# A change to a kernel

A Trainium2 kernel in raw Bass. Each change is traced through the code before it is run; then its result is given, and at the end why.

## The inputs

From the reference program:

~~~python
D_MODEL = 1024
BATCH = 1
SEQ = 512
DEPTH = 2
N_MIXERS = 2
SB_HEADS = 16
SB_HEAD_DIM = D_MODEL // SB_HEADS
SB_BLOCK = 128
RET_HEADS = 4
RET_QK_DIM = D_MODEL // RET_HEADS
RET_V_DIM = 2 * D_MODEL // RET_HEADS
RET_CHUNK = 128
ROPE_BASE = 10000.0
MLP_HIDDEN = 4 * D_MODEL
RMS_EPS = 1e-6
GN_EPS = 1e-6
N_SB_LAYERS = (DEPTH + N_MIXERS - 1) // N_MIXERS
N_RET_LAYERS = DEPTH // N_MIXERS
F32 = jnp.float32
DEPTH_2 = 1
CHUNK = 64
EPS = 1e-6
ATT_HEADS = 8
ATT_KV_HEADS = 2
ATT_HEAD_DIM = 64
IDX_HEADS = 8
IDX_HEAD_DIM = 64
TOPK_MAX = 256
Q_BLOCK = 128
MLSTM_HEADS = 4
MLSTM_QK_DIM = 64
MLSTM_V_DIM = 128
CONV_WIDTH = 4
MIX_A = ATT_HEADS * ATT_HEAD_DIM
MIX_B = MLSTM_HEADS * MLSTM_V_DIM
D_FF = 2816
D_IN = sum(SPLIT_WIDTHS)
_drawn_inputs = setup_inputs
def setup_inputs(seed=0):
    out = dict(first_inputs(seed))
    for name, value in second_inputs(seed + 1).items():
        if name != "x":
            out[name + "_2"] = value
    return out
def setup_inputs(seed=0):
    import zlib
    import numpy as np
    out = dict(_drawn_inputs(seed))
    spreads = {}
    factors = {'ffn1_norm_2': 5.055,
     'mix_norm_2': 3.714,
     'q_norm_2': 27.159,
     'k_norm_2': 27.619,
     'idx_k_norm_2': 26.335,
     'conv_b_2': 5.229,
     'b_i_2': 200.0,
     'b_f_2': 39.256,
     'm_head_norm_2': 47.407,
     'ffn2_norm_2': 21.759}
    for name, (base, spread) in spreads.items():
        noise = np.random.default_rng([zlib.crc32(name.encode()), seed]).standard_normal(out[name].shape)
        drawn = base * np.exp(spread * noise) if base else spread * noise
        out[name] = __import__('jax').numpy.asarray(drawn.astype(out[name].dtype))
    for name, factor in factors.items():
        out[name] = (out[name] * factor).astype(out[name].dtype)
    return out
~~~

## The kernel

This version passes the check below. Parts that the changes do not touch are left out, as marked.

~~~python
from contextlib import ExitStack
import numpy as np
import concourse.bass as bass
from concourse import mybir
F32 = mybir.dt.float32
F32R = mybir.dt.float32r
ALU = mybir.AluOpType
ACT = mybir.ActivationFunctionType
AX_X = mybir.AxisListType.X
SBUF_BYTES = 224 * 1024 - 32
ARENA_BYTES = 124032
P = 128
T = 512
TB = T // P
D = 1024
DC = D // P
KC = 8
EPS = 1e-6
# ... lines 19 to 24 left out
RET_HEADS, RET_QK, RET_V = 4, 256, 512
# ... lines 26 to 39 left out
MIX_STREAM = {"G": 0, "MX": 1, "MV": 5, "MO": 9, "K": 13, "Q": 15, "V": 19, "IK": 20, "IQ": 21, "GATE": 25}
# ... lines 41 to 46 left out
RET_QKV, RET_G = 8, 4
RUN_AT, N_RUN = {}, 0
# ... lines 49 to 57 left out
def slot_of(name, c=0):
    return MIX_ORDER.index((name, c))
# ... lines 60 to 75 left out
NEG_AT = [0, P, 3 * P, 6 * P]
NORMS = [("g_mix0", None), ("g_mlp0", RUN_AT["sb_out"]), ("g_mix1", RUN_AT["ret"] - DC),
# ... lines 78 to 83 stand in the diff
    return N_FINAL * DC + 2 * c + k - N_FINAL if k in (N_FINAL, N_FFN1) else k * DC + c
AHEAD_BANK = 2
# ... lines 86 to 106 left out
def pairs(eng, first, blocks, body, step=2, peel=False):
# ... lines 108 to 119 left out
def build(nc, stream, params, tables, tables_ret, tables_mix, x_in, out):
    with ExitStack() as ctx:
        where = [(nc.sbuf_base + 63) // 64 * 64]
        def sb(name, shape, dt=F32, over=None):
            size = int(np.prod(shape[1:])) * 4
            spot = where[0] if over is None else over
            t = nc.alloc_sbuf_tensor_at(name, shape, dt, offset=spot)
            if over is None:
                where[0] += (size + 31) // 32 * 32
            return t
        def sem(name):
            return ctx.enter_context(nc.semaphore(name))
        x_hi = sb("x_hi", [P, DC, T], F32R)
        x_lo = sb("x_lo", [P, DC, T], F32R)
        w_hi = sb("w_hi", [P, 2, KC, P], F32R)
        w_lo = sb("w_lo", [P, 2, KC, P], F32R)
        arena = where[0]
        top = arena + ARENA_BYTES
        where[0] = top
        h = sb("h", [P, DC, T])
        raw = sb("raw", [P, 2, KC, P])
# ... lines 141 to 157 stand in the diff
            c = PARAMS[name][0] + i
            return prm[0:rows, c:c + 1]
        where[0] = arena
        u_hi = sb("u_hi", [P, 2, KC, T], F32R)
        u_lo = sb("u_lo", [P, 2, KC, T], F32R)
        u_act = sb("u_act", [P, T])
        u = sb("u", [P, 2, T])
        sq_new = sb("sq_new", [P, T])
        std_final = sb("std_final", [P, T])
        inv_final = sb("inv_final", [P, T])
        where[0] = arena
        x_tok = sb("x_tok", [P, TB, D])
        where[0] = arena
# ... lines 171 to 187 left out
        where[0] = arena
        y_hi = sb("y_hi", [P, 2 * DC, T], F32R)
        y_lo = sb("y_lo", [P, 2 * DC, T], F32R)
        tab_ret = sb("tab_ret", [P, 2 + RET_HEADS, T])
# ... lines 192 to 210 left out
        r_sum, r_rstd = xn[:, 0], xn[:, 1]
        v_mean = sb("v_mean", [P, 2, TB])
        where[0] = arena
# ... lines 214 to 232 left out
        where[0] = mg_at
# ... lines 234 to 242 left out
        tab_mix = sb("tab_mix", [P, 6, P])
# ... lines 244 to 267 left out
        ps = ctx.enter_context(nc.psum_tensor("ps", [P, 8, T], F32))
# ... lines 269 to 286 left out
        def sig(name):
            if name not in made:
                made[name] = sem(name)
            return made[name]
        block = ctx.enter_context(nc.Block())
        @block.sync
        def _(sp):
            def load_x(i):
                cols = slice(i * D // 4, (i + 1) * D // 4)
                sp.dma_start(x_tok[:, :, cols], x_in.rearrange("(b p) d -> p b d", p=P)[:, :, cols]).then_inc(sig(f"x_in_{i}"), 16)
            def load(n):
                sp.wait_ge(lo_done, number(n, 1))
# ... lines 299 to 301 left out
            def load_as(n, block):
                sp.wait_ge(lo_done, n + 1)
                sp.dma_start(raw[:, n % 2], stream[block].rearrange("p (k m) -> p k m", m=P)).then_inc(raw_full[n % 2], 16)
# ... lines 305 to 307 left out
            def load_keys_and_gates(n):
                sp.wait_ge(lo_done, n + 1)
                index, gate = RUN_AT["mix"] + MIX_STREAM["IK"], RUN_AT["mix"] + MIX_STREAM["G"]
                part(n, 0, index, 0, IDX_DIM).then_inc(sig("parts_in"), 16)
                part(n, 64, gate, 32, 56).then_inc(sig("parts_in"), 16)
                part(n, GATE_IW, gate, 0, IDX_HEADS).then_inc(raw_full[n % 2], 16)
            def load_both_keys(n):
                sp.wait_ge(lo_done, n + 1)
# ... lines 316 to 318 left out
            def load_halves(n, block, half):
                sp.wait_ge(lo_done, n + 1)
                cols = slice(half * KC // 2 * P, (half + 1) * KC // 2 * P)
                sp.dma_start(raw[:, n % 2].rearrange("p (a k) m -> p a (k m)", a=2),
# ... lines 323 to 326 left out
            def load_run(first, last):
# ... lines 328 to 330 left out
                pairs(sp, first, (last - first) // 2 * 2, load_two)
                if (last - first) % 2:
                    load(last - 1)
            sp.dma_start(tab[:, 0], tables[:, 0]).then_inc(sig("ident_in"), 16)
            load_x(0)
            sp.dma_start(prm[:, 0:DC], params[:, 0:DC]).then_inc(sig("gain_in"), 16)
# ... lines 337 to 341 left out
            sp.dma_start(tab[:, 1:4], tables[:, 1:4]).then_inc(sig("tables_in"), 16)
# ... lines 343 to 352 stand in the diff
                    load_keys_and_gates(RUN_AT["mix"] + s)
                elif name == "KK":
# ... lines 355 to 360 left out
            for i in range(2):
                sp.wait_ge(stored[i], 16 * DC // 2)
        @block.scalar
        def _(act):
            def split_hi(n):
# ... lines 366 to 373 left out
                nc.scalar.activation(w_hi[:, slot(n)], raw[:, slot(n)], ACT.Copy).then_inc(hi_done, 1)
# ... lines 375 to 379 left out
            def chunk(k, c):
# ... lines 381 to 385 left out
                if k == N_FFN1:
                    nc.scalar.activation(x_hi[:, c], h[:, c], ACT.Copy, scale=g_both[:, c:c + 1]).then_inc(sig("xh_done"), 1)
                    for norm, gain in ((N_FINAL, 1.0), (N_FFN1, col("g_final", c))):
                        if c >= 1:
                            act.wait_ge(sig("sum_done"), square_at(norm, c - 1) + 1)
                        nc.scalar.activation(xn[:, norm - N_FINAL], h[:, c], ACT.Square, scale=gain).then_inc(sig("sq_done"), 1)
                    return
                nc.scalar.activation(x_hi[:, c], h[:, c], ACT.Copy, scale=col(name, c)).then_inc(sig("xh_done"), 1)
# ... lines 394 to 399 stand in the diff
                    nc.scalar.activation(std_final[:], ps[:, 4], ACT.Sqrt, bias=eps[:, 0:1]).then_inc(sig("std_done"), 1)
# ... lines 401 to 410 left out
            act.wait_ge(sig("consts"), 6)
            act.wait_ge(sig("tables_in"), 32)
# ... lines 413 to 416 left out
            def q_split(p):
                act.wait_ge(bank_free[slot(3 * p)], turn(3 * p, 2))
                nc.scalar.activation(q_hi[:, p % 2], sb_q[:], ACT.Copy).then_inc(sig("qh_done"), 1)
            def k_split(p):
                act.wait_ge(bank_free[slot(3 * p + 1)], turn(3 * p + 1, 2))
                nc.scalar.activation(k_hi[:, p % 2], sb_k[:], ACT.Copy).then_inc(sig("kh_done"), 1)
# ... lines 423 to 430 left out
            def sb_sp_hi(hd):
                act.wait_ge(sig("su_done"), 2 * (hd + 1))
                nc.scalar.activation(sp_hi[:, hd % 2], z_sp[:, hd % 2], ACT.Copy).then_inc(sig("sph_done"), 1)
# ... lines 434 to 436 left out
            def sb_o_hi(p):
                act.wait_ge(sig("av_done"), p + 1)
                nc.scalar.activation(o_hi[:, p], ps[:, o_bank(p)], ACT.Copy).then_inc(sig("oh_done"), 1)
# ... lines 440 to 464 left out
            def ahead_of_norm(first, k):
                for c in range(DC - 1):
                    split_hi(first + c + 2)
# ... lines 468 to 473 stand in the diff
                nc.scalar.activation(flat(u_hi[:, group % 2, at(t, scale, plus)]), u[:, plus],
                                     ACT.Copy).then_inc(sig("uh_done"), 1)
            def mlp(first, chunks_before, norm, next_norm):
                def up(n, t, group, before):
                    for i in range(2):
                        split_hi(later(n, i + 2))
                        if t is None and i == 0 and group == 0:
                            root(norm)
# ... lines 482 to 487 left out
            def ffn(first, chunks_before, norm, next_norm):
                def up(n, t, group, before):
                    split_hi(later(n, 2))
                    if t is None and group == 0:
                        root(norm)
                        if norm == N_FFN1:
# ... lines 494 to 519 left out
            def count(t, scale, plus):
                return plus if t is None else t * scale + plus
# ... lines 522 to 526 left out
            def r_value_high(t, i):
                act.wait_ge(sig("vcen_done"), count(t, 4, 4 * i + 4))
                for b in range(0, TB, 2):
                    nc.scalar.activation(rv_hi[:, b:b + 2], r_v[:, b:b + 2], ACT.Copy).then_inc(sig("rvh_done"), 1)
            def r_weight_high(t, i):
                act.wait_ge(sig("rp_done"), count(t, 4, 4 * i + 4))
                nc.scalar.activation(rp_hi, r_p[:], ACT.Copy).then_inc(sig("rph_done"), 1)
            def r_query_high(t, i):
                act.wait_ge(sig("rot_done"), count(t, 2, 2 * i + 1))
                nc.scalar.activation(rq_hi, r_q[:], ACT.Copy).then_inc(sig("rqkh_done"), 1)
            def r_key_high(t, i):
                act.wait_ge(sig("rot_done"), count(t, 2, 2 * i + 2))
                nc.scalar.activation(rk_hi, r_k[:], ACT.Copy).then_inc(sig("rqkh_done"), 1)
            def r_square(t, i):
# ... lines 541 to 546 stand in the diff
            def r_silu(n, e):
                freed(n)
                nc.scalar.activation(r_g[:, e], r_g[:, e], ACT.Silu).then_inc(sig("rgate_done"), 1)
            def r_high(t, i):
                for e in range(4):
                    act.wait_ge(sig("ry_done"), count(t, 4, 4 * i + e + 1))
                    nc.scalar.activation(flat(y_hi[:, at(t, 4, 4 * i + e)]), r_o[:, e],
                                         ACT.Copy).then_inc(sig("yh_done"), 1)
            def r_head(n, t):
                for m in range(12):
# ... lines 557 to 561 left out
                        r_weight_high(t, 0)
                    if m == 3:
# ... lines 564 to 573 stand in the diff
            def r_last(first):
                i = RET_HEADS - 1
                for m in range(RET_G + DC):
# ... lines 577 to 581 left out
                        r_weight_high(None, i)
                    if m < RET_G:
# ... lines 584 to 590 stand in the diff
            for j in range(RET_QKV):
                split_hi(RUN_AT["ret"] + j + 2)
                if j == 0:
                    root(N_MIX1)
# ... lines 595 to 599 left out
            r_last(RUN_AT["ret_out"] - RET_G)
            ahead_of_norm(RUN_AT["ret_out"] + DC, N_MLP1)
            act.wait_ge(sig("gain_done"), 1)
            mlp(RUN_AT["mlp1"], HIDDEN // P, N_MLP1, N_FFN1)
            ffn(RUN_AT["ffn1"], 2 * HIDDEN // P, N_FFN1, N_MIX)
            n0 = RUN_AT["mix"]
            def idx_square():
                nc.scalar.activation(n_sq[:], ikg[:], ACT.Square).then_inc(sig("hsq_done"), 1)
            def key_square():
                freed(n0 + slot_of("KK"))
                act.wait_ge(sig("hms_done"), 1)
                nc.scalar.activation(n_sq[:], xn[:, 0], ACT.Square).then_inc(sig("hsq_done"), 1)
            def key_twice():
                act.wait_ge(sig("hn_done"), 4)
                nc.scalar.activation(k_n[ATT_DIM:P, 0], k_n[0:ATT_DIM, 0], ACT.Copy).then_inc(sig("kd_done"), 1)
                nc.scalar.activation(k_n[0:ATT_DIM, 1], k_n[ATT_DIM:P, 1], ACT.Copy).then_inc(sig("kd_done"), 1)
# ... lines 616 to 630 left out
            def gate_high():
                act.wait_ge(sig("grow_done"), 5)
                nc.scalar.activation(g_rows[0:ML_HEADS], g_max[:], ACT.Copy).then_inc(sig("ghi_done"), 1)
            def gate_columns():
                act.wait_ge(sig("ma_in"), 1)
                rows = ps[:, 5, 0:2 * TB * ML_HEADS].rearrange("p (a b f) -> p a b f", a=2, b=TB)
                nc.scalar.activation(m_a[:, 0], rows[:, 0], ACT.Copy).then_inc(sig("ma_done"), 1)
# ... lines 638 to 643 left out
            def values_moved(c):
                act.wait_ge(sig("vt_mix"), 1 + c)
                nc.scalar.activation(m_v[:, c, :, 0:ML_V], ps[:, 5].rearrange("p (b f) -> p b f", b=TB),
                                     ACT.Copy).then_inc(sig("vt_moved"), 1)
# ... lines 648 to 650 left out
            def head_qk(h):
                act.wait_ge(sig("mqk_done"), h + 1)
                low, high = slice(0, ML_QK), slice(ML_QK, P)
                for rows in (low, high):
                    nc.scalar.activation(m_qk[rows, 0], ps[low, 0], ACT.Copy, scale=ML_QK ** -0.5).then_inc(sig("mq_moved"), 1)
                    nc.scalar.activation(m_qk[rows, 1], ps[high, 0], ACT.Copy).then_inc(sig("mq_moved"), 1)
# ... lines 657 to 676 left out
            def out_high(h):
                act.wait_ge(sig("my_done"), h + 1)
                nc.scalar.activation(yb_hi[:, h], m_y[:], ACT.Copy).then_inc(sig("yb_hi_done"), 1)
# ... lines 680 to 688 left out
            def query_copy():
                act.wait_ge(sig("qms_done"), 1)
                act.wait_ge(sig("hn_done"), 4)
                nc.scalar.activation(q_ms, ps[:, 1], ACT.Copy).then_inc(sig("qmc_done"), 1)
# ... lines 693 to 697 left out
            def att_values():
                act.wait_ge(sig("vt_mix"), 5)
                nc.scalar.activation(a_v[:].rearrange("p b f -> p (b f)"), ps[:, 5], ACT.Copy).then_inc(sig("vt_moved"), 1)
# ... lines 701 to 708 left out
            def att_turned(u):
# ... lines 710 to 715 left out
                nc.scalar.activation(p_t[:, u % 2, :, 0:seen], ps[:, 2:4, 0:seen], ACT.Copy).then_inc(sig("pt_done"), 1)
            def att_high(tb):
                act.wait_ge(sig("apv_done"), 4 * (tb + 1))
                nc.scalar.activation(ya_hi[:, :, tb * P:(tb + 1) * P], ps[:, 4 + tb % 2].rearrange("p (c f) -> p c f", c=4),
                                     ACT.Copy).then_inc(sig("ya_hi_done"), 1)
# ... lines 721 to 726 left out
            for s in range(MIX_SLOTS + DC):
# ... lines 728 to 789 left out
                if s >= MIX_SLOTS + 4:
                    for m in (2 * (s - MIX_SLOTS - 4), 2 * (s - MIX_SLOTS - 4) + 1):
                        act.wait_ge(sig("mg_done"), m + 1)
                        nc.scalar.activation(mg_hi[:, m], gates[:, 2 * m], ACT.Copy).then_inc(sig("mg_hi_done"), 1)
            ahead_of_norm(RUN_AT["w_out"], N_FFN2)
            def out_chunk(c):
# ... lines 796 to 798 left out
                nc.scalar.activation(out_tok[:, c % 2], ps[:, c % 2], ACT.Copy).then_inc(sig("out_ready"), 1)
# ... lines 800 to 802 left out
            ffn(RUN_AT["ffn2"], 2 * HIDDEN // P + D_FF // P, N_FFN2, None)
        @block.vector
        def _(dve):
# ... lines 806 to 809 left out
            def split_lo(n):
# ... lines 811 to 813 left out
                nc.vector.tensor_tensor(w_lo[:, slot(n)], raw[:, slot(n)], w_hi[:, slot(n)].bitcast(F32),
                                        ALU.subtract).then_inc(lo_done, 1)
# ... lines 816 to 818 left out
            def count(t, scale, plus):
                return plus if t is None else t * scale + plus
            def scaled(n, dst, scale=1.0, op=ALU.mult):
# ... lines 822 to 827 stand in the diff
                nc.vector.scalar_tensor_tensor(out=x_lo[:, c], in0=h[:, c], scalar=gain,
                                               in1=x_hi[:, c].bitcast(F32), op0=ALU.mult,
                                               op1=ALU.subtract).then_inc(sig("xl_done"), 1)
# ... lines 831 to 852 left out
            dve.wait_ge(sig("tables_in"), 32)
            dve.wait_ge(sig("consts"), 6)
# ... lines 855 to 857 left out
            def q_split(p):
                dve.wait_ge(sig("qh_done"), p + 1)
                nc.vector.tensor_tensor(q_lo[:, p % 2], sb_q[:], q_hi[:, p % 2].bitcast(F32),
                                        ALU.subtract).then_inc(sig("ql_done"), 1)
            def k_split(p):
                dve.wait_ge(sig("kh_done"), p + 1)
                nc.vector.tensor_tensor(k_lo[:, p % 2], sb_k[:], k_hi[:, p % 2].bitcast(F32),
                                        ALU.subtract).then_inc(sig("kl_done"), 1)
# ... lines 866 to 870 left out
            def sb_later(hd):
                sp = z_sp[:, hd % 2]
                dve.wait_ge(sig("sp_done"), hd + 1)
                nc.vector.tensor_tensor(sp[:, SUM_0A:SUM_0B].rearrange("p (a f) -> p a f", a=2),
                                        sp[:, S_AT[2]:S_AT[2] + 2 * P].rearrange("p (a f) -> p a f", a=2),
                                        sp[:, S_AT[1] + P:S_AT[1] + 5 * P].rearrange("p (a f) -> p a f", a=2)[:, :, 0:P],
                                        ALU.add).then_inc(sig("su_done"), 1)
                dve.wait_ge(sig("su_done"), 2 * hd + 1)
                nc.vector.tensor_tensor(sp[:, SUM_0B:SP_COLS], sp[:, S_AT[1] + 2 * P:S_AT[1] + 3 * P], sp[:, SUM_1:SUM_0B],
                                        ALU.add).then_inc(sig("su_done"), 1)
            def sb_sp_lo(hd):
                i = hd % 2
                dve.wait_ge(sig("sph_done"), hd + 1)
                nc.vector.tensor_tensor(sp_lo[:, i], z_sp[:, i], sp_hi[:, i].bitcast(F32),
                                        ALU.subtract).then_inc(sig("spl_done"), 1)
            def sb_o_lo(p):
                dve.wait_ge(sig("oh_done"), p + 1)
                nc.vector.tensor_tensor(o_lo[:, p], ps[:, o_bank(p)], o_hi[:, p].bitcast(F32),
                                        ALU.subtract).then_inc(sig("ol_done"), 1)
# ... lines 890 to 895 left out
            nc.vector.tensor_copy(tab_r[:], tab[:, 0:3]).then_inc(sig("tabr_done"), 1)
# ... lines 897 to 902 stand in the diff
                split_lo(n + 1)
# ... lines 904 to 936 left out
            def residual_of_norm(first, k, scale=1.0):
# ... lines 938 to 940 left out
                    low(k, c)
# ... lines 942 to 947 stand in the diff
                                                   op0=ALU.mult, op1=ALU.mult).then_inc(sig("final_done"), 1)
# ... lines 949 to 951 left out
            residual_of_norm(RUN_AT["sb_out"], N_MLP0)
            def hidden_lo(t, scale, plus, done, group):
                dve.wait_ge(sig("uh_done"), done)
                nc.vector.tensor_tensor(flat(u_lo[:, group % 2, at(t, scale, plus)]), u[:, plus],
                                        flat(u_hi[:, group % 2, at(t, scale, plus)]).bitcast(F32),
                                        ALU.subtract).then_inc(sig("ul_done"), 1)
            def mlp(first, chunks_before, norm, next_norm):
                def up(n, t, group, before):
                    for i in range(2):
                        if t is None and i == 0 and group == 0:
                            split_lo(later(n, 2))
                            inverse(norm)
# ... lines 964 to 1049 left out
            def r_decay(t, i):
                dve.wait_ge(sig("rs_done"), count(t, 1, i + 1))
                for kb in range(TB):
                    nc.vector.tensor_tensor(r_p[:, S_AT[kb]:S_AT[kb] + seen_by(kb)], s_flat[:, S_AT[kb]:S_AT[kb] + seen_by(kb)],
                                            flat(tab_ret[:, at(t, 1, 2 + i), 0:seen_by(kb)]), ALU.mult).then_inc(sig("rp_done"), 1)
            def r_value_low(t, i):
                for b in range(0, TB, 2):
                    dve.wait_ge(sig("rvh_done"), count(t, 2, 2 * i + b // 2 + 1))
                    nc.vector.tensor_tensor(rv_lo[:, b:b + 2], r_v[:, b:b + 2], rv_hi[:, b:b + 2].bitcast(F32),
                                            ALU.subtract).then_inc(sig("rvl_done"), 1)
            def r_weight_low(t, i):
                dve.wait_ge(sig("rph_done"), count(t, 1, i + 1))
                nc.vector.tensor_tensor(rp_lo[:], r_p[:], rp_hi.bitcast(F32), ALU.subtract).then_inc(sig("rpl_done"), 1)
            def r_query_low(t, i):
                dve.wait_ge(sig("rqkh_done"), count(t, 2, 2 * i + 1))
                nc.vector.tensor_tensor(rq_lo[:], r_q[:], rq_hi.bitcast(F32), ALU.subtract).then_inc(sig("rqkl_done"), 1)
            def r_key_low(t, i):
                dve.wait_ge(sig("rqkh_done"), count(t, 2, 2 * i + 2))
                nc.vector.tensor_tensor(rk_lo[:], r_k[:], rk_hi.bitcast(F32), ALU.subtract).then_inc(sig("rqkl_done"), 1)
            def r_squares(t, i):
                for e in range(1, 4):
                    dve.wait_ge(sig("rsq_done"), count(t, 4, 4 * i + e + 1))
# ... lines 1072 to 1077 stand in the diff
            def r_normed(t, i):
                step("rrstd_done", count(t, 1, i + 1))
# ... lines 1080 to 1086 left out
            def r_low(t, i):
                for e in range(4):
                    dve.wait_ge(sig("yh_done"), count(t, 4, 4 * i + e + 1))
                    nc.vector.tensor_tensor(flat(y_lo[:, at(t, 4, 4 * i + e)]), r_o[:, e],
                                            flat(y_hi[:, at(t, 4, 4 * i + e)]).bitcast(F32), ALU.subtract).then_inc(sig("yl_done"), 1)
            def r_head(n, t):
# ... lines 1093 to 1098 left out
                rotate(n, r_q, t, 2, between=decayed, ahead=lambda: r_weight_low(t, 0))
                rotate(later(n, 2), r_k, t, 3)
                for j in range(4):
                    r_value(later(n, 4 + j), t, 1, j)
                    split_lo(later(n, 6 + j))
                    if j == 0:
                        r_squares(t, 0)
# ... lines 1106 to 1111 stand in the diff
                r_inverse(t, 0)
                for e in range(4):
# ... lines 1114 to 1122 left out
            def r_last(first):
                i = RET_HEADS - 1
                for e in range(RET_G):
# ... lines 1126 to 1133 left out
                for c in range(DC):
                    n = first + RET_G + c
                    nc.vector.tensor_tensor(h[:, c], product(n), h[:, c], ALU.add).then_inc(bank_free[slot(n)], 1)
# ... lines 1137 to 1152 stand in the diff
            for j in range(4):
                r_value(first + 4 + j, None, 0, j)
# ... lines 1155 to 1162 left out
            r_last(RUN_AT["ret_out"] - RET_G)
            residual_of_norm(RUN_AT["ret_out"] + DC, N_MLP1)
# ... lines 1165 to 1167 left out
            mlp(RUN_AT["mlp1"], HIDDEN // P, N_MLP1, N_FFN1)
            ffn(RUN_AT["ffn1"], 2 * HIDDEN // P, N_FFN1, N_MIX)
            n0 = RUN_AT["mix"]
# ... lines 1171 to 1177 stand in the diff
                                      tab_mix_r[0:ML_HEADS, 0:ML_HEADS].bitcast(F32)).then_inc(sig("tabm_done"), 1)
                nc.vector.tensor_copy(ident_m[:], ident).then_inc(sig("tabm_done"), 1)
# ... lines 1180 to 1189 left out
            def gate_scan():
                total, first = g_sum[0:ML_HEADS], g_li[0:ML_HEADS]
                dve.wait_ge(sig("gexp_done"), 2)
                nc.vector.scalar_tensor_tensor(out=g_lf[:], in0=g_lf[:], scalar=0.0, in1=total, op0=ALU.min,
                                               op1=ALU.subtract).then_inc(sig("grow_done"), 1)
# ... lines 1195 to 1198 left out
                nc.vector.tensor_tensor(g_a[:], first, total, ALU.subtract).then_inc(sig("grow_done"), 1)
# ... lines 1200 to 1203 left out
            def gate_low():
                dve.wait_ge(sig("ghi_done"), 1)
                nc.vector.tensor_tensor(g_rows[32:32 + ML_HEADS], g_max[:], g_rows[0:ML_HEADS].bitcast(F32),
                                        ALU.subtract).then_inc(sig("glo_done"), 1)
# ... lines 1208 to 1339 left out
            def att_low(tb):
                dve.wait_ge(sig("ya_hi_done"), tb + 1)
                part = slice(tb * P, (tb + 1) * P)
                nc.vector.tensor_tensor(ya_lo[:, :, part], ps[:, 4 + tb % 2].rearrange("p (c f) -> p c f", c=4),
                                        ya_hi[:, :, part].bitcast(F32), ALU.subtract).then_inc(sig("ya_lo_done"), 1)
# ... lines 1345 to 1364 left out
            def merged_low(m):
                dve.wait_ge(sig("mg_hi_done"), m + 1)
                nc.vector.tensor_tensor(mg_lo[:, m], gates[:, 2 * m], mg_hi[:, m].bitcast(F32), ALU.subtract).then_inc(
# ... lines 1368 to 1421 left out
        def _(pool):
            for t, value in ((mean_d, 1 / D), (mean_v, 1 / RET_V), (one, 1.0), (neg_one, -1.0), (eps[:, 0:1], EPS), (eps[:, 1:2], EPS * EPS)):
                nc.gpsimd.memset(t, value).then_inc(sig("consts"), 1)
# ... lines 1425 to 1432 left out
            def head_low(h):
                pool.wait_ge(sig("yb_hi_done"), h + 1)
                nc.gpsimd.tensor_tensor(yb_lo[:, h], m_y[:], yb_hi[:, h].bitcast(F32), ALU.subtract).then_inc(sig("yb_lo_done"), 1)
            def add_square(k, c):
                total, square = (sq_sum, xn[:, c % 2]) if k not in (N_FINAL, N_FFN1) else (
                    (sq_sum, sq_new)[k - N_FINAL], xn[:, k - N_FINAL])
                pool.wait_ge(sig("sq_done"), square_at(k, c) + 1)
                if c == 0:
                    nc.gpsimd.tensor_copy(total[:], square).then_inc(sig("sum_done"), 1)
                else:
                    pool.wait_ge(sig("sum_done"), square_at(k, c - 1) + 1)
                    nc.gpsimd.tensor_tensor(total[:], total[:], square, ALU.add).then_inc(sig("sum_done"), 1)
# ... lines 1445 to 1451 stand in the diff
                        head_low(h)
# ... lines 1453 to 1456 left out
                elif k != N_FFN1:
# ... lines 1458 to 1460 left out
        def _(pe):
            pe.sem_inc(mm_done, 2)
            def bank_is_free(n):
                if ahead(later(n, -2)):
# ... lines 1465 to 1493 stand in the diff
                bank_is_free(n)
                pe.wait_ge(hi_done, number(n, 1))
                s, made = slot(n), split_norms.index(k) * DC
                for c in range(DC):
                    pe.wait_ge(sig("xh_done"), made + c + 1)
                    nc.tensor.matmul(ps[:, gemm_bank(n)], w_hi[:, s, c], x_hi[:, c], start=(c == 0), stop=False)
                    if c:
                        pe.wait_ge(sig("xl_done"), made + c)
                        nc.tensor.matmul(ps[:, gemm_bank(n)], w_hi[:, s, c - 1], x_lo[:, c - 1], start=False, stop=False)
                pe.wait_ge(lo_done, number(n, 3))
                for c in range(DC):
                    nc.tensor.matmul(ps[:, gemm_bank(n)], w_lo[:, s, c], x_hi[:, c], start=False, stop=False)
# ... lines 1506 to 1512 stand in the diff
                pe.wait_ge(sig(f"x_in_{c // 2}"), 16)
# ... lines 1514 to 1518 left out
            def first_product(n, c, w, x):
                return nc.tensor.matmul(ps[:, gemm_bank(n)], w[:, n, c], x[:, c], start=(c == 0 and w is w_hi and x is x_hi),
                                        stop=(c == DC - 1 and x is x_lo), skip_group_check=True)
            def high_of_x(n, chunks):
                pe.wait_ge(hi_done, n + 1)
                for c in chunks:
                    pe.wait_ge(sig("xh_done"), c + 1)
                    first_product(n, c, w_hi, x_hi)
            def low_of_weights(n):
                pe.wait_ge(lo_done, n + 3)
                for c in range(DC):
                    first_product(n, c, w_lo, x_hi)
# ... lines 1531 to 1548 left out
            pe.wait_ge(sig("consts"), 6)
# ... lines 1550 to 1552 left out
            pe.wait_ge(sig("tables_in"), 32)
# ... lines 1554 to 1621 left out
            pe.wait_ge(sig("tabr_done"), 2)
            o_first = RUN_AT["sb_out"]
            early = range(DC - 1)
            for p in range(DC):
# ... lines 1626 to 1639 left out
                if p + 1 < DC:
                    of_x(n + 2)
# ... lines 1642 to 1644 left out
            def run(first, blocks, hi, lo, kc=KC):
                def two(n, _):
                    dense(n, hi, lo, kc)
                    dense(later(n, 1), hi, lo, kc)
                pairs(pe, first, blocks, two)
            run(o_first + 2, DC - 2, lambda k: o_hi[:, k], lambda k: o_lo[:, k])
            def groups(sizes, first, chunks_before, per_chunk, norm):
                n = first
                for g in range(len(sizes) + 1):
                    if g < len(sizes):
                        new = 4 if g == 0 else 0
# ... lines 1656 to 1662 stand in the diff
                        b = (g - 1) % 2
                        pe.wait_ge(sig("ul_done"), chunks_before + sum(sizes[:g]))
                        if n + DC < N_RUN:
                            run(n, DC, lambda k: u_hi[:, b, k], lambda k: u_lo[:, b, k], sizes[g - 1])
                        else:
                            for c in range(DC):
                                dense(n + c, lambda k: u_hi[:, b, k], lambda k: u_lo[:, b, k], sizes[g - 1])
# ... lines 1670 to 1673 left out
            groups(MLP_GROUPS, RUN_AT["mlp0"], 0, 1, N_MLP0)
# ... lines 1675 to 1691 left out
            def r_out(t, i):
                pe.wait_ge(sig("rpl_done"), count(t, 1, i + 1))
                pe.wait_ge(sig("rvl_done"), count(t, 2, 2 * i + 2))
                for e in range(4):
                    for kb in range(TB):
                        c = S_AT[kb]
                        for j, (v, p) in enumerate(((rv_hi, rp_hi), (rv_hi, rp_lo), (rv_lo, rp_hi))):
                            last = nc.tensor.matmul(ps[:, e, kb * P:T], v[:, kb, e * P:(e + 1) * P], p[:, c:c + seen_by(kb)],
# ... lines 1700 to 1707 stand in the diff
                    if m == 0 and t is None:
                        pe.wait_ge(sig("rv_done"), 3)
                        r_turn(later(n, -1), 3)
                    if m == 0:
# ... lines 1712 to 1718 stand in the diff
                            pe.wait_ge(sig("rv_done"), count(t, 4, m - 1))
                        r_turn(later(n, m - 1), m - 5)
            def r_last(first):
                i = RET_HEADS - 1
                for e in range(RET_G):
                    of_x(first + e)
                    if e == 0:
                        r_scores(None, i)
                r_out(None, i)
                for c in range(DC):
# ... lines 1729 to 1742 stand in the diff
                    r_turn(first + j - 1, j - 5)
            pairs(pe, first + RET_QKV, 12 * (RET_HEADS - 1), r_head, step=12, peel=True)
            r_last(RUN_AT["ret_out"] - RET_G)
            pe.wait_ge(sig("yl_done"), 2 * DC)
            run(RUN_AT["ret_out"] + DC, DC, lambda k: y_hi[:, DC + k], lambda k: y_lo[:, DC + k])
            groups(MLP_GROUPS, RUN_AT["mlp1"], HIDDEN // P, 1, N_MLP1)
            groups(FFN_GROUPS, RUN_AT["ffn1"], 2 * HIDDEN // P, 2, N_FFN1)
            n0 = RUN_AT["mix"]
# ... lines 1751 to 1897 left out
            def of_pair(j):
# ... lines 1899 to 1907 left out
                hi, lo = (yb_hi, yb_lo) if j < 4 else (ya_hi, ya_lo)
                for half, bank in enumerate((GEMM_BANK + slot(n), slot(n))):
                    if j == 0 and half:
                        pe.wait_ge(sig("arow_done"), 2 * ATT_UNITS)
                    for k in range(4):
                        for i, (w, x) in enumerate(((w_hi, hi), (w_hi, lo), (w_lo, hi))):
# ... lines 1914 to 1916 left out
            for s in range(MIX_SLOTS + DC):
# ... lines 1918 to 1924 stand in the diff
                    moved(n0)
                    turn_chunk(ikg).then_inc(sig("iw_turned"), 1)
# ... lines 1927 to 2108 left out
~~~

## The check

Each version is built for the chip and then run in the instruction-level simulator with its race detector on. The run must end, and the outputs must be finite and agree with the reference within bounds. A version can fail by a data race, a semaphore race, a deadlock, NaN or inf, wrong values, a read of memory that it has not written, or a refusal by the build. The simulator fills memory that was never written with NaN and refuses most reads of bytes that still belong to an earlier tile.

## Change 1, to the kernel above

~~~diff
--- before.py
+++ after.py
@@ -78,6 +78,7 @@
          ("g_mlp1", RUN_AT["mlp1"] - DC), ("g_final", RUN_AT["ffn1"] - DC), ("ffn1_norm", RUN_AT["ffn1"] - DC),
          ("mix_norm", RUN_AT["mix"] - DC), ("ffn2_norm", RUN_AT["w_out"])]
 N_MIX0, N_MLP0, N_MIX1, N_MLP1, N_FINAL, N_FFN1, N_MIX, N_FFN2 = range(8)
+TWO_PART = (N_MLP0, N_MIX1, N_MLP1, N_MIX, N_FFN2)
 def norm_turn(k):
     return {N_FFN1: N_FINAL, N_FINAL: N_FFN1}.get(k, k) + 1
 def square_at(k, c):
@@ -141,17 +142,24 @@
         prm = sb("prm", [P, n_param])
         tab = sb("tab", [P, 4, P])
         ident, neg_tri, strict, head_mean = (tab[:, i] for i in range(4))
+        ones_at = where[0]
         ones = sb("ones", [P, 4, P])
+        mean_r = sb("mean_r", [P, 2, P], F32R, over=ones_at)
         mean_d, mean_v, one, neg_one = (ones[:, i] for i in range(4))
         eps_mean_d = neg_one
         eps = sb("eps", [P, 2])
         g_both = sb("g_both", [P, 2 * DC])
+        std_at = where[0]
         std = sb("std", [P, T])
+        sum_hi = sb("sum_hi", [P, T], F32R, over=std_at)
         rstd = sb("rstd", [P, T], over=top - T * 4)
         u_sum = rstd
         sq_sum = rstd
+        sq_lo = sb("sq_lo", [P, T], F32R, over=top - T * 4)
         inv = sb("inv", [P, T])
+        xn_at = where[0]
         xn = sb("xn", [P, 2, T])
+        r_sum_lo = sb("r_sum_lo", [P, T], F32R, over=xn_at)
         out_tok = xn
         assert where[0] <= SBUF_BYTES
         def col(name, i=0, rows=P):
@@ -343,10 +351,10 @@
             sp.dma_start(prm[:, DC:n_param], params[:, DC:n_param]).then_inc(sig("tables_in"), 16)
             load_run(2, RUN_AT["ret"] - DC)
             sp.wait_ge(sig("ul_done"), HIDDEN // P)
-            sp.dma_start(tab_ret[:], tables_ret).then_inc(sig("tables_ret_in"), 16)
+            sp.dma_start(tab_ret[:], tables_ret).then_inc(sig("tables_in"), 16)
             load_run(RUN_AT["ret"] - DC, RUN_AT["mlp1"] + DC)
             sp.wait_ge(mm_done, RUN_AT["mlp1"] + 2 + 1)
-            sp.dma_start(tab_mix[:], tables_mix).then_inc(sig("tables_mix_in"), 16)
+            sp.dma_start(tab_mix[:], tables_mix).then_inc(sig("tables_in"), 16)
             load_run(RUN_AT["mlp1"] + DC, RUN_AT["mix"])
             for s, (name, c) in enumerate(MIX_ORDER):
                 if name == "IKG":
@@ -394,6 +402,10 @@
                 if c >= 2:
                     act.wait_ge(sig("sum_done"), k * DC + c - 1)
                 nc.scalar.activation(xn[:, c % 2], h[:, c], ACT.Square).then_inc(sig("sq_done"), 1)
+            def sum_high(k):
+                if k in TWO_PART:
+                    act.wait_ge(sig("sum_done"), (k + 1) * DC)
+                    nc.scalar.activation(sum_hi[:], sq_sum[:], ACT.Copy).then_inc(sig("msh_done"), 1)
             def root(k):
                 act.wait_ge(sig("ms_done"), norm_turn(k))
                 if k == N_FINAL:
@@ -468,6 +480,7 @@
                     chunk(k, c)
                 chunk(k, DC - 1)
                 split_hi(first + DC + 1)
+                sum_high(k)
             ahead_of_norm(RUN_AT["sb_out"], N_MLP0)
             def hidden_hi(t, scale, plus, done, group):
                 act.wait_ge(sig("u_done"), done)
@@ -541,6 +554,9 @@
                 for e in range(4):
                     act.wait_ge(sig("rav_done"), count(t, 4, 4 * i + e + 1))
                     nc.scalar.activation(r_o[:, e], ps[:, e], ACT.Square).then_inc(sig("rsq_done"), 1)
+            def r_sum_high(t, i):
+                act.wait_ge(sig("rsum_done"), count(t, 3, 3 * i + 3))
+                nc.scalar.activation(sum_hi[:], r_sum, ACT.Copy).then_inc(sig("rsumh_done"), 1)
             def r_root(t, i):
                 act.wait_ge(sig("rvar_done"), count(t, 1, i + 1))
                 nc.scalar.activation(std[:], ps[:, 5], ACT.Sqrt, bias=eps[:, 0:1]).then_inc(sig("rstd_in"), 1)
@@ -564,10 +580,11 @@
                         r_square(t, 0)
                     if m == 4:
                         r_query_high(t, 1)
-                    if m == 5:
-                        r_root(t, 0)
+                    if m == 4:
+                        r_sum_high(t, 0)
                     if m == 6:
                         r_key_high(t, 1)
+                        r_root(t, 0)
                     if m >= 8:
                         r_silu(later(n, m), m - 8)
                 r_high(t, 0)
@@ -584,7 +601,9 @@
                         r_silu(first + m, m)
                     if m == RET_G - 1:
                         r_square(None, i)
-                    if m == RET_G + 1:
+                    if m == RET_G:
+                        r_sum_high(None, i)
+                    if m == RET_G + 2:
                         r_root(None, i)
                     if m == RET_G + 4:
                         r_high(None, i)
@@ -822,6 +841,10 @@
                 nc.vector.scalar_tensor_tensor(out=dst, in0=product(n), scalar=scale, in1=inv[:], op0=op,
                                                op1=ALU.mult).then_inc(bank_free[slot(n)], 1)
             split_norms = [k for k in range(len(NORMS)) if k != N_FINAL]
+            def sum_low(k):
+                if k in TWO_PART:
+                    dve.wait_ge(sig("msh_done"), TWO_PART.index(k) + 1)
+                    nc.vector.tensor_tensor(sq_lo[:], sq_sum[:], sum_hi[:].bitcast(F32), ALU.subtract).then_inc(sig("msl_done"), 1)
             def low(k, c):
                 dve.wait_ge(sig("xh_done"), split_norms.index(k) * DC + c + 1)
                 gain = g_both[:, c:c + 1] if k == N_FFN1 else col(NORMS[k][0], c)
@@ -897,6 +920,7 @@
             nc.vector.tensor_copy(neg_one_r[:], neg_one).then_inc(sig("tabr_done"), 1)
             scaled(2, sb_v[:])
             split_lo(3)
+            nc.vector.tensor_copy(mean_r[:], ones[:, 0:2]).then_inc(sig("tabr_done"), 1)
             for p in range(DC):
                 a, b = 2 * p, 2 * p + 1
                 n = 3 * (p + 1)
@@ -942,6 +966,7 @@
                 add_product(first + DC - 1, h[:, DC - 1], scale)
                 low(k, DC - 1)
                 split_lo(first + DC + 1)
+                sum_low(k)
             def residual_of_final(first, scale):
                 for c in range(DC):
                     nc.vector.scalar_tensor_tensor(out=h[:, c], in0=h[:, c], scalar=col("g_final", c), in1=inv_final[:],
@@ -1072,6 +1097,9 @@
                     if e > 1:
                         step("rsum_done", count(t, 3, 3 * i + e - 1))
                     nc.vector.tensor_tensor(r_sum, r_sum if e > 1 else r_o[:, 0], r_o[:, e], ALU.add).then_inc(sig("rsum_done"), 1)
+            def r_sum_low(t, i):
+                dve.wait_ge(sig("rsumh_done"), count(t, 1, i + 1))
+                nc.vector.tensor_tensor(r_sum_lo[:], r_sum, sum_hi[:].bitcast(F32), ALU.subtract).then_inc(sig("rsuml_done"), 1)
             def r_inverse(t, i):
                 dve.wait_ge(sig("rstd_in"), count(t, 1, i + 1))
                 nc.vector.reciprocal(r_rstd, std[:]).then_inc(sig("rrstd_done"), 1)
@@ -1106,6 +1134,7 @@
                     else:
                         r_values(t, 1, j - 1)
                     if j == 1:
+                        r_sum_low(t, 0)
                         r_query_low(t, 1)
                     if j == 3:
                         r_key_low(t, 1)
@@ -1137,16 +1166,17 @@
                     split_lo(n + 2)
                     if c == 0:
                         r_squares(None, i)
-                    if c == 2:
+                    if c == 1:
+                        r_sum_low(None, i)
+                    if c == 3:
                         r_inverse(None, i)
-                    if c == 3:
                         r_normed(None, i)
                     if c == 4:
                         r_gated(None, i)
                     if c == 5:
                         r_low(None, i)
             s_flat = ps[:, 0:3].rearrange("p a b -> p (a b)")
-            dve.wait_ge(sig("tables_ret_in"), 16)
+            dve.wait_ge(sig("tables_in"), 48)
             first = RUN_AT["ret"]
             rotate(first, r_q, None, 0)
             rotate(first + 2, r_k, None, 1)
@@ -1171,7 +1201,7 @@
             def moved(n):
                 dve.wait_ge(bank_free[slot(n)], turn(n, 2))
             def tables():
-                dve.wait_ge(sig("tables_mix_in"), 16)
+                dve.wait_ge(sig("tables_in"), 64)
                 nc.vector.tensor_copy(tab_mix_r[:, 0:5], tab_mix[:, 0:5]).then_inc(sig("tabm_done"), 1)
                 step("tabm_done", 1)
                 nc.vector.tensor_copy(tab_mix_r[32:32 + ML_HEADS, 0:ML_HEADS],
@@ -1445,7 +1475,7 @@
             for k in range(len(NORMS)):
                 if k == N_MLP0:
                     pool.wait_ge(sig("tabr_done"), 2)
-                    nc.gpsimd.memset(eps_mean_d, EPS / D).then_inc(sig("eps_mean_done"), 1)
+                    nc.gpsimd.memset(eps_mean_d, EPS / D).then_inc(sig("consts"), 1)
                 if k == N_FFN2:
                     mix_constants()
                     for h in range(ML_HEADS):
@@ -1465,29 +1495,36 @@
                     pe.wait_ge(bank_free[slot(n)], turn(n))
                 elif not ahead(n):
                     pe.wait_ge(bank_free[slot(n)], turn(n, 1))
-            def dense(n, hi, lo, kc=KC):
+            def dense(n, hi, lo, kc=KC, between=None):
                 pe.wait_ge(hi_done, number(n, 1))
                 bank_is_free(n)
                 s = slot(n)
                 for k in range(kc):
                     for i, x in enumerate((hi, lo)):
                         nc.tensor.matmul(ps[:, gemm_bank(n)], w_hi[:, s, k], x(k), start=(k == 0 and i == 0), stop=False)
+                if between is not None:
+                    between()
                 pe.wait_ge(lo_done, number(n, 3))
                 for k in range(kc):
                     last = nc.tensor.matmul(ps[:, gemm_bank(n)], w_lo[:, s, k], hi(k), start=False, stop=(k == kc - 1))
                 last.then_inc(mm_done, 1)
             def count(t, scale, plus):
                 return plus if t is None else t * scale + plus
-            def of_x(n):
-                dense(n, lambda k: x_hi[:, k], lambda k: x_lo[:, k])
+            def of_x(n, between=None):
+                dense(n, lambda k: x_hi[:, k], lambda k: x_lo[:, k], between=between)
             split_norms = [k for k in range(len(NORMS)) if k != N_FINAL]
             def mean_square(k):
                 pe.wait_ge(sig("sum_done"), (k + 1) * DC)
                 if k == N_FFN1:
-                    pe.wait_ge(sig("eps_mean_done"), 1)
-                    nc.tensor.matmul(ps[:, 5], mean_d, sq_new[:], start=True, stop=False)
+                    pe.wait_ge(sig("consts"), 7)
+                    nc.tensor.matmul(ps[:, 5], mean_r[:, 0].bitcast(F32), sq_new[:], start=True, stop=False)
                     nc.tensor.matmul(ps[:, 5], eps_mean_d, sq_sum[:], start=False, stop=True).then_inc(sig("ms_done"), 1)
-                    nc.tensor.matmul(ps[:, 4], mean_d, sq_sum[:], start=True, stop=True).then_inc(sig("ms_done"), 1)
+                    nc.tensor.matmul(ps[:, 4], mean_r[:, 0].bitcast(F32), sq_sum[:], start=True, stop=True).then_inc(sig("ms_done"), 1)
+                elif k in TWO_PART:
+                    pe.wait_ge(sig("tabr_done"), 3)
+                    pe.wait_ge(sig("msl_done"), TWO_PART.index(k) + 1)
+                    nc.tensor.matmul(ps[:, 5], mean_r[:, 0], sum_hi[:], start=True, stop=False)
+                    nc.tensor.matmul(ps[:, 5], mean_r[:, 0], sq_lo[:], start=False, stop=True).then_inc(sig("ms_done"), 1)
                 else:
                     nc.tensor.matmul(ps[:, 5], mean_d, sq_sum[:], start=True, stop=True).then_inc(sig("ms_done"), 1)
             def of_new_x(n, k):
@@ -1506,7 +1543,8 @@
                 pe.wait_ge(sig("xl_done"), made + DC)
                 last = nc.tensor.matmul(ps[:, gemm_bank(n)], w_hi[:, s, DC - 1], x_lo[:, DC - 1], start=False, stop=True)
                 last.then_inc(mm_done, 1)
-                mean_square(k)
+                if k not in TWO_PART:
+                    mean_square(k)
             def turn_block(dst, src):
                 return nc.tensor.transpose(dst, src, ident)
             def turn_x(c):
@@ -1656,7 +1694,7 @@
                         if g == 0:
                             of_new_x(n, norm)
                             for i in range(1, new):
-                                of_x(n + i)
+                                of_x(n + i, (lambda: mean_square(norm)) if i == 1 and norm in TWO_PART else None)
                         run(n + new, sizes[g] * per_chunk - new, lambda k: x_hi[:, k], lambda k: x_lo[:, k])
                         n += sizes[g] * per_chunk
                     if g >= 1:
@@ -1700,8 +1738,9 @@
                                                     start=(kb == 0 and j == 0), stop=(kb == TB - 1 and j == 2))
                     last.then_inc(sig("rav_done"), 1)
             def r_variance(t, i):
-                pe.wait_ge(sig("rsum_done"), count(t, 3, 3 * i + 3))
-                nc.tensor.matmul(ps[:, 5], mean_v, r_sum, start=True, stop=True).then_inc(sig("rvar_done"), 1)
+                pe.wait_ge(sig("rsuml_done"), count(t, 1, i + 1))
+                nc.tensor.matmul(ps[:, 5], mean_r[:, 1], sum_hi[:], start=True, stop=False)
+                nc.tensor.matmul(ps[:, 5], mean_r[:, 1], r_sum_lo[:], start=False, stop=True).then_inc(sig("rvar_done"), 1)
             def r_head(n, t):
                 for m in range(12):
                     of_x(later(n, m))
@@ -1712,7 +1751,7 @@
                         r_scores(t, 0)
                     if m == 3:
                         r_out(t, 0)
-                    if m == 5:
+                    if m == 6:
                         r_variance(t, 0)
                     if 5 <= m < 9:
                         if m >= 6:
@@ -1729,14 +1768,14 @@
                     if c == 0:
                         pe.wait_ge(sig("yl_done"), DC)
                     dense(first + RET_G + c, lambda k: y_hi[:, k], lambda k: y_lo[:, k])
-                    if c == 1:
+                    if c == 2:
                         r_variance(None, i)
             first = RUN_AT["ret"]
             for j in range(8):
                 if j == 0:
                     of_new_x(first, N_MIX1)
                 else:
-                    of_x(first + j)
+                    of_x(first + j, (lambda: mean_square(N_MIX1)) if j == 1 else None)
                 if j >= 5:
                     if j >= 6:
                         pe.wait_ge(sig("rv_done"), j - 5)
@@ -1918,7 +1957,7 @@
                 if s == 0:
                     of_new_x(n0, N_MIX)
                 elif s < MIX_SLOTS:
-                    of_x(n0 + s)
+                    of_x(n0 + s, (lambda: mean_square(N_MIX)) if s == 1 else None)
                 else:
                     of_pair(s - MIX_SLOTS)
                 if s == 2:
~~~

### Trace

1. The hunks in order.
 - `TWO_PART` names five norms.
 - New overlays: `mean_r` on `ones[:,0:2]`, `sum_hi` on `std`, `sq_lo` on `rstd`/`sq_sum`, `r_sum_lo` on `xn[:,0]`.
 - SP: `tables_ret_in` and `tables_mix_in` fold into `tables_in`.
 - ACT: `sum_high` (`msh_done`) and `r_sum_high` (`rsumh_done`); `r_root` moves from m 5 to 6, and from RET_G+1 to RET_G+2.
 - DVE: `sum_low` (`msl_done`), the `mean_r` copy (`tabr_done` 3), `r_sum_low` (`rsuml_done`); in `r_last` the inverse moves to c=3; table waits become 48 and 64.
 - Pool: the epsilon memset signals `consts`.
 - PE: a `between` hook; `mean_square` becomes two F32R matmuls into bank 5, in block n+1; `r_variance` moves to m=6 and c=2.

2. Space and operands. Each `over=` leaves `where[0]` alone, so nothing grows. `mean_r` is 2*128*4 = 1024 bytes, exactly the first two planes of `ones`; the other three overlays are 2048 bytes on 2048. PE's F32R operands are written as F32R: `mean_r` by `tensor_copy`, `sum_hi` by `activation`, the lows by `tensor_tensor`. The FFN1 branch bitcasts `mean_r` to F32 beside F32 sums, so types match.

3. Can the `tables_in` wait of 32 be met by the wrong DMA? The first two DMAs give 32. `tab_ret` is issued after `ul_done` reaches `HIDDEN // P`. That needs ACT's `uh_done`, DVE's `ul_done` and PE's mlp0 products, and all three engines stand after their wait for 32. So 32 was consumed before 48 can start. `tab_mix` follows `mm_done` at `RUN_AT["mlp1"] + 3`, which needs retention results, hence DVE past 48. The Trainium skill's DMA page warns about two DMAs in flight sharing a semaphore; here the third is not issued until the first two have landed, nor the fourth until the third has.

4. `consts`: Pool makes six increments, then the seventh only after `tabr_done` 2 and after N_MIX0's squares. A wait for 6 needs the six memsets, because the seventh is behind them on Pool and behind DVE's own wait for 6. PE waits for 7 at N_FFN1, when `eps_mean_d` is ready. No printed line adds another increment.

5. `mean_r` in place. Does PE still read `mean_d` in N_MIX0 when DVE rewrites it? The copy follows `scaled(2, sb_v[:])`, which uses `inv`, which needs std, which needs `ms_done` 1. The values 1/1024 and 1/512 are powers of two and keep their bits. Pool's memset writes `ones[:,3]`, not planes 0 and 1. PE waits `tabr_done` 3 before the first F32R read; retention comes after that. The older waits for 2 stay valid, as the third increment comes later on the same engine.

6. `sum_hi` and `sq_lo`, first use k=N_MLP0=1. ACT waits `sum_done` 16 and writes `sum_hi`, `msh_done` 1. DVE waits 1, reads `sq_sum` and `sum_hi`, and writes the same elements of `sq_lo`; `msl_done` 1. PE waits 1, sends both into bank 5 with start then stop, and `ms_done` rises once. ACT's `root` writes `std` over `sum_hi` after `ms_done`, when PE has read it. The earlier reciprocal of `std` precedes the products behind these squares. The last, N_FFN2, has index 4 and waits for 5 on both sides. Pool's next write of `sq_sum` depends on products scaled with this root. `norm_turn` stays correct: one increment per norm, two for the FFN1 pair.

7. Does moving `mean_square` into block n+1 deadlock? ACT runs `split_hi(first + DC + 1)`, the high part of block n+1, then `sum_high`. DVE does `split_lo` of n+1, then `sum_low`. PE finishes n, does the high products of n+1, then waits `msl_done`; Pool's sum depends on none of those products. DVE next runs `split_lo(later(n, 2))`, needing only ACT's split of n+2 after block n, and then `inverse`. PE finishes n+1 with a low part already present. Block n+2's bank waits only for block n-2, read before the root. The same holds at j==1 and s==1; hidden mix lines cannot be traced, but the root there needs nothing beyond block n+1's first half.

8. The hook sits inside an open accumulation. The skill's PSUM page says a starting matmul clears bits only in its own bank; the mean goes to bank 5 and the dense group to `gemm_bank(n)`. Bank 5 as a gemm bank would have collided with the earlier mean before block n was read, so the printed placement holds. At m=5 `r_turn` now precedes variance. `r_turn`'s bank is left out. In the old order variance was immediately followed by turn 0 with no printed wait, which argues for another bank.

9. `r_head`, waits by hand. DVE j=0: value n+4, `split_lo(n+6)`, `r_squares`, `rsum_done` 3. ACT m=4 has split n+6 first, then writes `sum_hi`. DVE j=1: value n+5, split n+7, turned value 0 (PE m=5), then `r_sum_low`. PE m=6: dense n+6, whose low exists since j=0, then variance on `rsuml_done` 1. ACT m=6 roots after splitting n+8, so DVE j=2 is not starved. A middle head waits 6 and 2, the third 9 and 3, consistent with `3 * i + 3` and `i + 1`. The next `r_squares` writes `r_sum` only after `r_inverse`, which needs `rvar_done`, so PE has left `r_sum_lo`. `sum_hi` likewise waits behind `step("rrstd_done", ...)`.

10. `r_last`, i=3. DVE c=0 gives `rsum_done` 12, ACT m=4 gives `rsumh_done` 4, DVE c=1 gives `rsuml_done` 4, PE takes it after c=2, ACT roots at m=6 after split first+8. DVE c=2 needs that split only; c=3 needs product first+7, which follows variance, and split first+9, which follows the root. Inverse then normed stand together with the step wait between them. ACT's `r_high` at m=8 is met by `r_gated` at c=4. No cycle.

11. Values: high plus residual restores the sum closely, and power-of-two means are exact, so accuracy should stay near fp32.

12. Nothing found fails. The riskiest new access is `sum_hi` over `std`; it closes by `act.wait_ge(sig("ms_done"), norm_turn(k))` and, in retention, by `rvar_done`. The forecast is a pass, with residual doubt in hidden mix lines.

Verdict before the run: it passes the check (chance of passing: 84 in 100).

### Result

The version passed the check. It also gave the right result on a Trainium2 chip.

## Why change 1 passed

A near version read memory that it had not written, or went out of bounds:

~~~text
RuntimeError: Attempt to read data for sbuf tensor ones_57 (id: 14) accessed memory that's potentially conflicting with
  - mean_r_58 (line 127, 
~~~

From that version to this one:

~~~diff
--- before.py
+++ after.py
@@ -1518,7 +1518,7 @@
                 if k == N_FFN1:
                     pe.wait_ge(sig("consts"), 7)
-                    nc.tensor.matmul(ps[:, 5], mean_d, sq_new[:], start=True, stop=False)
+                    nc.tensor.matmul(ps[:, 5], mean_r[:, 0].bitcast(F32), sq_new[:], start=True, stop=False)
                     nc.tensor.matmul(ps[:, 5], eps_mean_d, sq_sum[:], start=False, stop=True).then_inc(sig("ms_done"), 1)
-                    nc.tensor.matmul(ps[:, 4], mean_d, sq_sum[:], start=True, stop=True).then_inc(sig("ms_done"), 1)
+                    nc.tensor.matmul(ps[:, 4], mean_r[:, 0].bitcast(F32), sq_sum[:], start=True, stop=True).then_inc(sig("ms_done"), 1)
                 elif k in TWO_PART:
                     pe.wait_ge(sig("tabr_done"), 3)
~~~

The easiest place to break is `mean_r`, an F32R tensor laid over `ones[:,0:2]`, the bytes named `mean_d` and `mean_v`. Once DVE runs `nc.vector.tensor_copy(mean_r[:], ones[:, 0:2])`, those bytes belong to `mean_r`. The deciding rule comes from the check and the message: most reads through the earlier tensor of bytes now held by another are refused, this matmul operand's among them.

The near version kept `mean_d` in two of the N_FFN1 matmuls. Its message says a read of `ones_57` conflicts with `mean_r_58`, and only those two operands differ. This version reads `mean_r[:, 0].bitcast(F32)` there, the owner's name with an F32 type.

No other printed late read uses the old name. `r_variance` takes `mean_r[:, 1]` and the `TWO_PART` branch takes `mean_r[:, 0]`. The `else` branch with `mean_d` now serves N_MIX0 alone, and the copy follows `scaled(2, sb_v[:])`, which needs `inv` and so that norm's `ms_done`. `one` and `neg_one` are planes 2 and 3, outside `mean_r`.

By value, 1/1024 and 1/512 are powers of two, so the copied bytes would likely be unchanged and the near version likely harmless on a chip; not run.

The trace in hindsight. The forecast was right. Step 5 decided most: it ordered N_MIX0's read of `mean_d` before the copy. The ownership rule was missed, though: step 2 treats the N_FFN1 bitcast as making "types match", step 5 notes that the values keep their bits and does not ask which tensor owns the bytes at N_FFN1, and step 12 ranks `sum_hi` over `std` as riskiest. The near run shows the bitcast's other job, naming the owner of the bytes. Step 8 rests on inference about left-out lines for the `r_turn` and gemm banks, and steps 7 and 12 leave hidden mix lines open; the pass settles those doubts for the simulator, and the correct chip result agrees.

To carry over. When a change lays a new tensor over part of an old one, list every later read of those bytes under the old name or its aliases, including branches whose values would be identical.
